# Forward pass of a conditioned network of feed-forward and mixer blocks

A Trainium2 kernel in Tile, and a series of changes to it. Each change is traced through the code, then its result is given.

The kernel keeps the residual `h` in SBUF and runs two feed-forward blocks, three mixers and two MLPs over it in sequence. `Stream` loads weight tiles in chunks of eight and splits each into high and low F32R parts, and `mm` sums three products per tile on the Tensor engine into a PSUM bank. `ada` fills the columns of `mod` one at a time on the Vector engine; `gain`, `shift` and `gate` read those columns. `Pre` scales the residual, gathers its squares, and lets `first` start the next block's projections before the normalisation factor is applied; `first_whole` runs after `stat`, on normalised rows. Order between engines comes from dependencies tracked on the tiles in the order in which the code writes and reads them.

## The inputs

The reference program's inputs, by name, type and shape:

~~~text
x: float32 [1, 256, 1024]
c: float32 [1, 1024]
w_ada: float32 [1, 1024, 9216]
b_ada: float32 [1, 9216]
norm_ffn1: float32 [1, 1024]
w_ffn1_up: float32 [1, 1024, 5632]
w_ffn1_down: float32 [1, 2816, 1024]
norm_mix: float32 [1, 1024]
w_in: float32 [1, 1024, 7712]
conv_a: float32 [1, 3, 512]
conv_dn: float32 [1, 5, 3072]
a_log_fwd: float32 [1, 8]
dt_bias_fwd: float32 [1, 8]
a_log_bwd: float32 [1, 8]
dt_bias_bwd: float32 [1, 8]
dn_norm: float32 [1, 128]
w_a_out: float32 [1, 512, 1024]
w_b_out: float32 [1, 1024, 1024]
w_out: float32 [1, 1024, 1024]
norm_ffn2: float32 [1, 1024]
w_ffn2_up: float32 [1, 1024, 5632]
w_ffn2_down: float32 [1, 2816, 1024]
norm_final: float32 [1024]
meta_2: float32 [16, 1024]
norm_g_2: float32 [2, 4, 1024]
mlp_w1_2: float32 [2, 1024, 4096]
mlp_w2_2: float32 [2, 4096, 1024]
ev_w_in_2: float32 [1, 1024, 2304]
ev_mu_2: float32 [1, 1792]
ev_w0_2: float32 [1, 512]
ev_w_up_2: float32 [1, 64, 512]
ev_a0_2: float32 [1, 512]
ev_a_up_2: float32 [1, 64, 512]
ev_g_up_2: float32 [1, 128, 512]
ev_k_k_2: float32 [1, 512]
ev_k_a_2: float32 [1, 512]
ev_r_k_2: float32 [1, 8, 64]
ev_ln_w_2: float32 [1, 512]
ev_ln_b_2: float32 [1, 512]
ev_pool_w_2: float32 [1, 4, 128, 128]
ev_pool_scale_2: float32 [1, 512]
ev_w_out_2: float32 [1, 1024, 1024]
od_w_in_2: float32 [1, 1024, 3072]
od_lambda_2: float32 [1, 4, 64]
od_subln_w_2: float32 [1, 128]
od_w_out_2: float32 [1, 1024, 1024]
~~~

## The kernel

This version passes the check below. Parts that the changes do not touch are left out, as marked.

~~~python
import math
from contextlib import ExitStack, contextmanager
import numpy as np
import concourse.bass as bass
import concourse.tile as tile
from concourse import mybir
F32 = mybir.dt.float32
F32R = mybir.dt.float32r
AF = mybir.ActivationFunctionType
ALU = mybir.AluOpType
PSUM = bass.MemoryType.PSUM
P = 128
D = 1024
KD = D // P
T1 = 256
NM = 16
T2 = T1 + NM
NFF = 22
NF2 = 32
CH = 8
EPS = 1e-6
GN_EPS = 64e-5
SUBLN_EPS = 1e-5
POOL_WINDOWS = (2, 4, 8, 16)
ROPE_THETA = 10000.0
DEC = math.exp(-0.5)
LAM_INIT = 0.8 - 0.6 * math.exp(-0.3)
BASE = 32
NB = P // BASE
class Layout:
    def __init__(self):
        self.at = {}
        self.n = 0
    def add(self, name, n):
        self.at[name] = (self.n, n)
        self.n += n
PAR = Layout()
# ... lines 38 to 44 left out
CON = Layout()
# ... lines 46 to 59 left out
def constants():
    out = [np.zeros((P, l.n), np.float32) for l in (CON, CO2, CO3)]
    def put(name, a):
        for l, t in zip((CON, CO2, CO3), out):
            if name in l.at:
                o, n = l.at[name]
                t[:, o : o + n] = a
# ... lines 67 to 78 left out
    ang = np.arange(T2, dtype=np.float32)[None, :] * np.tile(inv.astype(np.float32), 4)[:, None]
# ... lines 80 to 95 left out
class Net:
    def __init__(self, ctx, tc, A):
        self.tc, self.nc, self.A, self.ctx = tc, tc.nc, A, ctx
        nc = self.nc
        pool = lambda name, bufs, **kw: ctx.enter_context(tc.tile_pool(name=name, bufs=bufs, **kw))
# ... lines 101 to 107 left out
        self.ones = self.cp.tile([P, P], F32, name="ones")
# ... lines 109 to 113 left out
        self.mod = self.cp.tile([P, 72], F32, name="mod")
        self.par = self.cp.tile([P, PAR.n], F32, name="par")
        nc.scalar.dma_start(self.par, A["par"])
        self.con = self.cp.tile([P, CON.n], F32, name="con")
        self.h = self.ap.tile([P, KD, T2], F32, name="h")
        self.xh = self.ap.tile([P, KD, T2], F32R, name="xh")
        self.xl = self.ap.tile([P, KD, T2], F32R, name="xl")
    @contextmanager
    def pool(self, name, bufs=1, side=None):
        with self.tc.tile_pool(name=name, bufs=bufs, side=side, reuse_waits="tile") as p:
            yield p
    def hv(self, k, T):
        return self.h[:, k, T2 - T :]
    def P_(self, name, i=None, n=1):
        o, w = PAR.at[name]
        return self.par[:, o : o + w] if i is None else self.par[:, o + i : o + i + n]
    def C_(self, name):
        for l, t in ((CON, "con"), (CO2, "co2"), (CO3, "co3")):
            if name in l.at:
                o, w = l.at[name]
                return getattr(self, t)[:, o : o + w]
    def fill(self, v):
        if v not in self.epst:
            t = self.cp.tile([P, 1], F32, name=f"fill{len(self.epst)}")
# ... lines 138 to 140 left out
    def chain(self, ins):
        if self.last_act is not None:
            self.tc.add_manual_dep(
# ... lines 144 to 155 left out
    def load_const2(self):
        self.co2 = self.ctx.enter_context(self.pool("con2", 1, "right")).tile([P, CO2.n], F32, name="co2")
        self.nc.gpsimd.dma_start(self.co2, self.A["co2"])
    def lin(self, name):
        return self.pl.tile([P, 512], F32, name="pl")
    def aux(self, name=None):
        return self.pa.tile([P, 512], F32, name="pa")
    def stream(self, name):
        return Stream(self, self.A[name])
    def split(self, hi, lo, src):
        self.nc.scalar.copy(hi, src)
        self.nc.vector.tensor_tensor(lo, src, hi, op=ALU.subtract)
    def mm(self, ps, ws, t0, xh, xl, nk):
        mm = self.nc.tensor.matmul
        for k in range(nk):
            wh, wl = ws.get(t0 + k)
            mm(ps, wh, xh[:, k], start=(k == 0), stop=False)
            mm(ps, wh, xl[:, k], start=False, stop=False)
            mm(ps, wl, xh[:, k], start=False, stop=(k == nk - 1))
        if t0 + nk < ws.nt:
            ws.get(t0 + nk)
    def rsqrt(self, out, x, scale, eps):
        self.act(out, x, AF.Ln, bias=self.fill(eps), scale=scale)
        self.act(out, out, AF.Exp, scale=-0.5)
    def ada_init(self, bufs, parts=1, side=None):
        nc = self.nc
        self.ada_st = ExitStack()
        self.ada_parts = parts
        self.adap = self.ada_st.enter_context(self.pool("ada", bufs, side))
        self.cact = self.adap.tile([P, D], F32, name="cact", bufs=1)
        row = self.cact[:1]
        nc.sync.dma_start(row, self.A["c"])
        for o in (0, 512):
            ps = self.aux()
            nc.tensor.matmul(ps, self.ones[:1], row[:, o : o + 512], start=True, stop=True)
            self.act(self.cact[:, o : o + 512], ps, AF.Silu)
    def ada(self, blocks):
        nc, V = self.nc, self.nc.vector
        n = D // self.ada_parts
        for j in blocks:
            b = self.P_("b_ada", j)
            for i in range(self.ada_parts):
                q = slice(n * i, n * i + n)
                w = self.adap.tile([P, n], F32, name="adaw")
                nc.sync.dma_start(w, self.A["w_ada"][:, j, q])
                raw = self.tp.tile([P, 1], F32, name="adar", bufs=4)
                V.tensor_tensor_reduce(
                    out=w, in0=w, in1=self.cact[:, q], scale=1.0, scalar=0.0, op0=ALU.mult, op1=ALU.add, accum_out=raw,
                )
                V.tensor_tensor(self.mod[:, j : j + 1], raw, b, op=ALU.add)
                b = self.mod[:, j : j + 1]
    def some(self, late, per):
        self.owed += per
        n = int(self.owed)
        self.owed -= n
        self.ada(late[:n])
        del late[:n]
    def gain(self, name, i, ks=slice(0, KD)):
        if name not in self.gains:
            self.gains[name] = self.cp.tile([P, KD], F32, name=f"gain_{name}")
        o, a = 8 * (3 * i + 1), PAR.at[name][0]
        self.nc.vector.scalar_tensor_tensor(
            self.gains[name][:, ks], self.mod[:, o + ks.start : o + ks.stop], 1.0,
            self.par[:, a + ks.start : a + ks.stop], op0=ALU.add, op1=ALU.mult,
        )
        return self.gains[name]
    def shift(self, i):
        return self.mod[:, 3 * i * 8 : (3 * i + 1) * 8]
    def gate(self, i):
        return self.mod[:, (3 * i + 2) * 8 : (3 * i + 3) * 8]
    def run(self, x, meta, out):
        nc = self.nc
        self.ada_init(6)
        for k in range(0, KD, 2):
            nc.sync.dma_start(self.h[:, k : k + 2, NM:], x[:, k : k + 2])
        pre = Pre(self, T1, self.gains_of("norm_ffn1"), self.shift(0), burst=True)
        whole = self.adap.tile([P, KD, T1], F32, name="whole", bufs=1)
        for k in range(KD):
            pre.square(k, whole[:, k])
        pre.stat()
        ws = self.stream("up1")
        def ready(k):
            self.ada((8 + k, k))
            self.gain("norm_ffn1", 0, slice(k, k + 1))
        pre.first_whole(ws, 16, 0, whole, ready)
        nc.sync.dma_start(self.h[:, :, :NM], meta)
        nc.sync.dma_start(self.con, self.A["con"])
        mix = lambda _: Pre(self, T1, self.gains_of("norm_mix"), self.shift(1))
        late = [o + m for m in range(KD) for o in (16, 32, 24)]
        pre = self.ffn(pre, ws, "down1", 0, mix, late, 1.0, 2, "norm_mix")
        self.ada_st.close()
        pre = self.mixer1(pre)
        ws = self.stream("up2")
        pre.first(ws, 4, False)
        self.ada_init(2)
        pre = self.ffn(pre, ws, "down2", 2, lambda pool: FinalPre(self, pool, self.gain2(0, 0)), [*range(64, 72)], 0.5, 0)
        self.ada_st.close()
        self.load_const2()
        pre = self.mixer_even(pre)
        pre = self.mlp(pre, 0, "mlp1_0", "mlp2_0", lambda: Pre(self, T2, self.gain2(1, 0), burst=True))
        pre = self.mixer_odd(pre)
        self.mlp(pre, 1, "mlp1_1", "mlp2_1", None, out)
    def gains_of(self, name):
        if name not in self.gains:
            self.gains[name] = self.cp.tile([P, KD], F32, name=f"gain_{name}")
        return self.gains[name]
    def ffn(self, pre, ws, down, i, after, late, up, dn, norm=None):
        nc, T = self.nc, T1
        xh, xl = pre.normalize()
        with self.pool("ff") as hp:
            hh = hp.tile([P, NFF, T], F32R, name="hh")
            hl = hp.tile([P, NFF, T], F32R, name="hl")
            n0 = len(pre.ps)
            for j in range(NFF):
                s = hp.tile([P, T], F32, name="s", bufs=2)
                g = hp.tile([P, T], F32, name="g", bufs=2)
                if 2 * j < n0 and not pre.whole:
                    ba, bb = pre.scale(s, 2 * j), pre.scale(g, 2 * j + 1)
                    self.act(s, s, AF.Silu, bias=ba)
                    nc.vector.scalar_tensor_tensor(g, g, bb, s, op0=ALU.add, op1=ALU.mult)
                else:
                    if 2 * j < n0:
                        pa, pb = pre.ps[2 * j : 2 * j + 2]
                    else:
                        pa, pb = self.lin("pa"), self.lin("pb")
                        self.mm(pa[:, :T], ws, 16 * j, xh, xl, KD)
                        self.mm(pb[:, :T], ws, 16 * j + 8, xh, xl, KD)
                    self.act(s, pa[:, :T], AF.Silu)
                    nc.vector.tensor_tensor(g, pb[:, :T], s, op=ALU.mult)
                if 2 * j >= n0:
                    self.some(late, up)
                self.split(hh[:, j], hl[:, j], g)
            g2 = hp.tile([P, KD], F32, name="g2", bufs=1)
            gt = self.gate(i)
            ws = self.stream(down)
            nxt = None
            for m in range(KD):
                self.some(late, dn)
                nc.vector.tensor_scalar_mul(g2[:, m : m + 1], gt[:, m : m + 1], 0.5)
                if m == 0:
                    nxt = after(hp)
                ps = self.lin("pd")
                self.mm(ps[:, :T], ws, NFF * m, hh, hl, NFF)
                hm = self.hv(m, T)
                nc.vector.scalar_tensor_tensor(hm, ps[:, :T], g2[:, m : m + 1], hm, op0=ALU.mult, op1=ALU.add)
                if norm:
                    self.gain(norm, i + 1, slice(m, m + 1))
                nxt.feed(m)
            nxt.stat()
        return nxt
    def conv(self, y, ps, tile_, T):
        w = lambda i: self.P_("conv_dn", 5 * tile_ + i)
        self.nc.scalar.activation(y, ps, AF.Copy, scale=w(2))
        for i in (0, 1, 3, 4):
# ... lines 310 to 312 left out
    def mixer1(self, pre):
        nc, tc, T = self.nc, self.tc, T1
        V, S, G, PE = nc.vector, nc.scalar, nc.gpsimd, nc.tensor
        H = 8
        wk = self.stream("w_k")
        pre.first(wk, 4, False)
        xh, xl = pre.normalize()
        ident = self.C_("ident")
        o = CON.at["neg_f"][0]
        neg = self.con[:, o : o + 2 * P].rearrange("p (d o t) -> p d o t", d=2, o=1).to_broadcast([P, 2, 2, P])
        tri = (self.C_("tri_f"), self.C_("tri_b"))
        blocks = lambda ps, n: ps[:, : n * P].rearrange("p (a t) -> p a t", a=n)
        with ExitStack() as st:
            tmp, keep, side = ExitStack(), ExitStack(), ExitStack()
            mp = keep.enter_context(self.pool("mx"))
            vt = mp.tile([P, 2, 48], F32, name="vt")
            bd = mp.tile([P, 2, 16], F32, name="bd")
            bo = mp.tile([P, 16], F32, name="bo")
            nk = mp.tile([P, H, 2], F32, name="nk")
            nq = mp.tile([P, H, 2], F32, name="nq")
            A = mp.tile([P, 3, H, 2, P], F32, name="A")
            dq = mp.tile([P, H, 2, 3, P], F32, name="dq")
            kv = mp.tile([P, H, T], F32, name="kv")
            on = mp.tile([P, H, T], F32, name="on")
            Ua = mp.tile([P, 2, 2, H, P], F32, name="Ua")
            Ta = mp.tile([P, 2, 2, H, 2 * BASE], F32, name="Ta")
# ... lines 339 to 341 left out
            yah = yp.tile([P, 4, T], F32R, name="yah")
            yal = yp.tile([P, 4, T], F32R, name="yal")
# ... lines 344 to 349 left out
            for h in range(4):
                y = mt.tile([P, T], F32, name="kf")
# ... lines 352 to 361 left out
            s1 = self.dram.tile([2 * H * 2, P, BASE], F32, name="s1")
            fill = self.conv_branch(mt, xh, xl, yah, yal)
            for h4 in range(0, H, 4):
                self.act(kv[:, h4 : h4 + 4], kv[:, h4 : h4 + 4], AF.Silu)
                for h in range(h4, h4 + 4):
                    k = kv[:, h]
                    sq = mt.tile([P, T], F32, name="sqk")
# ... lines 369 to 372 left out
                    ln = mt.tile([P, 2], F32, name="ln")
                    self.act(ln, ps[:, 0:2], AF.Ln, bias=self.fill(EPS))
                    self.act(nk[:, h], ln, AF.Exp, scale=0.5)
                    bdh = mt.tile([P, 2, 2], F32, name="bdh")
                    V.tensor_tensor(bdh, bd[:, :, h::8], ln.rearrange("p (b o) -> p b o", o=1).to_broadcast([P, 2, 2]),
                                    op=ALU.subtract)
                    boh = mt.tile([P, 2], F32, name="boh")
# ... lines 380 to 413 left out
            for hp in range(H):
                raw = mt.tile([P, 2, T], F32, name="raw")
# ... lines 416 to 423 left out
                for e in range(2):
                    h = (2 * hp + e) % H
                    ps = self.aux()
                    if hp < H // 2:
                        sq = mt.tile([P, T], F32, name="sqq")
                        S.activation(sq, raw[:, e], AF.Square, scale=P * math.sqrt(EPS))
                        for b in range(2):
                            PE.matmul(ps[:, b : b + 1], sq[:, P * b : P * b + P], self.ones[:, 0:1], start=True, stop=True)
                        S.copy(nq[:, h], ps[:, 0:2])
                        ps = self.aux()
                        for b in range(2):
                            PE.matmul(ps[:, T * b : T * b + T], kv[:, h, P * b : P * b + P], raw[:, e], start=True, stop=True)
                        scores(dq[:, h], ps, dq[:, h])
                    else:
                        for b in range(2):
                            PE.transpose(ps[:, P * b : P * b + P], raw[:, e, P * b : P * b + P], ident)
                        for b in range(2):
                            S.activation(kv[:, h, P * b : P * b + P], ps[:, P * b : P * b + P], AF.Copy,
                                         scale=nk[:, h, b : b + 1])
            for _ in inv:
                pass
            tmp.close()
            side.close()
            m2 = side.enter_context(self.pool("mx2", 1, "right"))
            gs = m2.tile([P, 2 * KD, T], F32, name="gs")
            mt = tmp.enter_context(self.pool("m3", 3))
            self.ada_init(3, 2, "right")
            late = [*range(40, 64)]
            fill = self.gates(xh, xl, gs, on, late)
            def solve(h):
                yield from self.inverse(
                    mt, lambda d, k, r, c: A[r, 2 * k, h, d, c], lambda d, k, r, c: Ua[r, d, k, h, c],
                    lambda d, k, r, c: Ta[r, d, k, h, c], (0, 1), 2,
                )
                vtok = blocks(kv[:, h], 2)
                ys = mt.tile([P, 4, P], F32, name="ys")
                ps = self.aux()
                for d in range(2):
                    PE.matmul(ps[:, P * d : P * d + P], Ua[:, d, d, h], vtok[:, d], start=True, stop=True)
                S.copy(ys[:, 0::3], blocks(ps, 2))
                yield
                ps = self.aux()
                for d in range(2):
                    k = 1 - d
                    PE.matmul(ps[:, P * k : P * k + P], A[:, 1, h, d], ys[:, 3 * d], start=True, stop=True)
                V.tensor_tensor(vtok, vtok, blocks(ps, 2), op=ALU.subtract)
                yield
                ps = self.aux()
                for d in range(2):
                    PE.matmul(ps[:, P * d : P * d + P], Ua[:, d, 1 - d, h], vtok[:, 1 - d], start=True, stop=True)
                S.copy(ys[:, 1:3], blocks(ps, 2))
                yield
                po = self.aux()
                q = lambda d, lo, hi: dq[:, h, d, lo:hi].rearrange("p s t -> p (s t)")
                PE.matmul(po[:, :T], ys[:, 0], q(0, 0, 2), start=True, stop=False)
                PE.matmul(po[:, :T], ys[:, 3], q(1, 1, 3), start=False, stop=False)
                PE.matmul(po[:, P:T], ys[:, 1], q(0, 2, 3), start=False, stop=False)
                PE.matmul(po[:, :P], ys[:, 2], q(1, 0, 1), start=False, stop=True)
                sq = ys[:, 0:2].rearrange("p b t -> p (b t)")
                S.activation(sq, po[:, :T], AF.Square)
                yield
                ps = self.aux()
                PE.matmul(ps[:, :T], self.ones, sq, start=True, stop=False)
                for b in range(2):
                    o = slice(P * b, P * b + P)
                    PE.matmul(ps[:, o], nq[:, h, b : b + 1].to_broadcast([P, P]), ident, start=False, stop=b == 1)
                self.rsqrt(sq, ps[:, :T], 1.0 / P, EPS * P * EPS)
                V.scalar_tensor_tensor(sq, po[:, :T], self.P_("dn_norm"), sq, op0=ALU.mult, op1=ALU.mult)
                V.tensor_tensor(on[:, h], sq, on[:, h], op=ALU.mult)
# ... lines 493 to 495 left out
            for f in range(H):
                self.split(xh[:, f], xl[:, f], on[:, f])
            self.ada_st.close()
            tmp.close()
            keep.close()
            m1 = tmp.enter_context(self.pool("m4"))
            mh = m1.tile([P, KD, T], F32R, name="mh")
            ml = m1.tile([P, KD, T], F32R, name="ml")
            wa, wbs, wo = self.stream("w_a_out"), self.stream("w_b_out"), self.stream("w_out")
            for m in range(KD):
                pa = self.lin("pa")
                self.mm(pa[:, :T], wa, 4 * m, yah, yal, 4)
                V.tensor_tensor(gs[:, m], pa[:, :T], gs[:, m], op=ALU.mult)
            for m in range(KD):
                pb = self.lin("pb")
                self.mm(pb[:, :T], wbs, 8 * m, xh, xl, 8)
                V.tensor_tensor(gs[:, 8 + m], pb[:, :T], gs[:, 8 + m], op=ALU.mult)
                V.tensor_tensor(gs[:, m], gs[:, m], gs[:, 8 + m], op=ALU.add)
                self.split(mh[:, m], ml[:, m], gs[:, m])
            gt = self.gate(1)
            nxt = Pre(self, T, self.gain("norm_ffn2", 2), self.shift(2))
            for m in range(KD):
                ps = self.lin("po")
                self.mm(ps[:, :T], wo, 8 * m, mh, ml, KD)
                hm = self.hv(m, T)
                V.scalar_tensor_tensor(hm, ps[:, :T], gt[:, m : m + 1], hm, op0=ALU.mult, op1=ALU.add)
                nxt.feed(m)
            nxt.stat()
            tmp.close()
            side.close()
            return nxt
    def conv_branch(self, pool, xh, xl, yah, yal):
        nc, T = self.nc, T1
        V, S, G = nc.vector, nc.scalar, nc.gpsimd
        ws = self.stream("w_ca")
        for f in range(4):
            cv = pool.tile([P, T], F32, name="cv")
            ps, p2 = self.lin("ca"), self.lin("ca")
            self.mm(ps[:, :T], ws, (3 * f) * KD, xh, xl, KD)
            S.copy(cv, ps[:, :T])
            yield
            self.mm(p2[:, :T], ws, (3 * f + 1) * KD, xh, xl, KD)
            V.tensor_tensor(cv, p2[:, :T], cv, op=ALU.mult)
            yield
            y = pool.tile([P, T], F32, name="cy")
            w = lambda i: self.P_("conv_a", 3 * f + i)
            S.activation(y, cv, AF.Copy, scale=w(1))
            V.scalar_tensor_tensor(y[:, 1:], cv[:, : T - 1], w(0), y[:, 1:], op0=ALU.mult, op1=ALU.add)
# ... lines 544 to 548 left out
            yield
    def gates(self, xh, xl, gs, on, late):
        nc, T = self.nc, T1
        ws = self.stream("w_gz")
        for f in range(3 * KD):
            dst, g = (on, f) if f < KD else (gs, f - KD)
            ps = self.lin("gs")
            self.mm(ps[:, :T], ws, f * KD, xh, xl, KD)
            nc.scalar.copy(dst[:, g], ps[:, :T])
            if f % KD == KD - 1:
                x = dst[:, g - KD + 1 : g + 1]
                self.act(x, x, AF.Silu if f < KD else AF.Sigmoid)
            self.some(late, 1)
            yield
    def decays(self, mp, xh, xl, vt, bd, bo):
        nc, T, R = self.nc, T1, 48
        V, S, G, PE = nc.vector, nc.scalar, nc.gpsimd, nc.tensor
        wb = mp.tile([P, KD, 32], F32, name="wb")
        nc.sync.dma_start(wb, self.A["w_ba"])
        wbh = mp.tile([P, KD, P], F32R, name="wbh")
        wbl = mp.tile([P, KD, P], F32R, name="wbl")
        zero = mp.tile([P, KD, P], F32, name="zero")
# ... lines 571 to 582 left out
        sg = mp.tile([R, 1], F32, name="sg")
        G.memset(sg[:32], -1.0)
        G.memset(sg[32:], 1.0)
        co = mp.tile([R, 1], F32, name="co")
# ... lines 587 to 589 left out
        xb = mp.tile([R, T], F32, name="xb")
        S.activation(xb, ps[:R, :T], AF.Identity, bias=self.P_("dtb")[:R], scale=sg)
        ex = mp.tile([R, T], F32, name="ex")
# ... lines 593 to 614 left out
    def base_inverse(self, mp, s1, Ua, Ta):
        nc, H = self.nc, 8
        V, G = nc.vector, nc.gpsimd
        pb = mp.tile([P, BASE, BASE], F32, name="pb")
        s2 = self.dram.tile([2, 2 * H * 2, P, BASE], F32, name="s2")
# ... lines 620 to 624 left out
        pu = mp.tile([P, BASE, BASE], F32, name="pu")
        G.memset(pu, 0.0)
        G.memset(pu.rearrange("p r c -> p (r c)")[:, :: BASE + 1], 1.0)
        pt = mp.tile([P, BASE, BASE], F32, name="pt")
# ... lines 629 to 649 left out
    def inverse(self, mt, at, U, Tt, dirs, nk):
        nc = self.nc
        V, S, PE = nc.vector, nc.scalar, nc.tensor
        half = lambda b, n: slice(n * b, n * b + n)
        every = slice(0, nk)
        for n in (BASE, 2 * BASE):
            todo = [(d, *((g, g + 1) if d == 0 else (g + 1, g))) for d in dirs for g in range(0, P // n, 2)]
            two = lambda ps: ps[:, : nk * n].rearrange("p (k t) -> p k t", k=nk)
            ps = self.aux()
            for d, a, b in todo:
                ra, rb = half(a, n), half(b, n)
                ca = half(a % 2, n) if n == BASE else half(0, n)
                for k in range(nk):
                    PE.matmul(ps[rb, n * k : n * k + n], at(d, k, ra, rb), Tt(d, k, ra, ca), start=True, stop=True)
            Y = mt.tile([P, nk, 2 * BASE], F32, name="Y")
            if len(dirs) == 2:
                S.copy(Y[:, :, :n], two(ps))
            else:
                for d, a, b in todo:
                    rb = half(b, n)
                    S.copy(Y[rb, :, :n], two(ps[rb]))
            yield
            ps = self.aux()
            for d, a, b in todo:
                ra, rb = half(a, n), half(b, n)
                for k in range(nk):
                    PE.matmul(ps[ra, n * k : n * k + n], Y[rb, k, :n], U(d, k, rb, rb), start=True, stop=True)
            if n == BASE:
                p2 = self.aux()
                for d, a, b in todo:
                    rb = half(b, n)
                    for k in range(nk):
                        PE.matmul(p2[rb, n * k : n * k + n], U(d, k, rb, rb), Y[rb, k, :n], start=True, stop=True)
                for d, a, b in todo:
                    rb = half(b, n)
                    V.tensor_scalar_mul(Tt(d, every, rb, half(a % 2, n)), two(p2[rb]), -1.0)
            for d, a, b in todo:
                ra, rb = half(a, n), half(b, n)
                S.mul(U(d, every, ra, rb), two(ps[ra]), -1.0)
            yield
    def norm_g(self, i, j, k):
        return self.P_("norm_g", (4 * i + j) * 8 + k)
    def gain2(self, i, j):
        o, _ = PAR.at["norm_g"]
        return self.par[:, o + (4 * i + j) * 8 : o + (4 * i + j + 1) * 8]
    def post(self, pool, i, j, T, ws, xh, xl, nk, nxt, out=None, part=None):
        nc = self.nc
        m = pool.tile([P, KD, T], F32, name="m")
        st = Pre(self, T, None)
        for k in range(KD):
            ps = self.lin("po")
            sq = self.tp.tile([P, T2], F32, name="sq", bufs=2)[:, :T]
# ... lines 702 to 724 left out
    def mlp(self, pre, i, w1, w2, nxt, out=None):
        nc, T = self.nc, pre.T
        ws = self.stream(w1)
        pre.first(ws, 4)
        with self.pool("ml") as hp:
            xh, xl = pre.normalize()
            r2 = self.tp.tile([P, T2], F32, name="r2", bufs=1)[:, :T]
            nc.scalar.activation(r2, pre.r, AF.Square)
            hh = hp.tile([P, NF2, T], F32R, name="hh")
            hl = hp.tile([P, NF2, T], F32R, name="hl")
            for j in range(NF2):
                if j < 4:
                    ps = pre.ps[j]
                else:
                    ps = self.lin("p1")
                    self.mm(ps[:, :T], ws, KD * j, xh, xl, KD)
                r = hp.tile([P, T], F32, name="r", bufs=2)
                nc.scalar.activation(r, ps[:, :T], AF.Relu)
                nc.vector.scalar_tensor_tensor(r, ps[:, :T], 0.0, r, op0=ALU.max, op1=ALU.mult)
                if j < 4:
                    nc.vector.tensor_tensor(r, r, r2, op=ALU.mult)
                self.split(hh[:, j], hl[:, j], r)
            return self.post(hp, i, 3, T, self.stream(w2), hh, hl, NF2, nxt, out)
    def mixer_even(self, pre):
        nc, T = self.nc, T2
        V, S, G, PE = nc.vector, nc.scalar, nc.gpsimd, nc.tensor
        ws = self.stream("ev_w_in")
        pre.first(ws, 6, False)
        xh, xl = self.xh, self.xl
        ident, half = self.C_("ident"), self.C_("half")
        CK = ((0, NM), (NM, NM + P), (NM + P, T2))
        NQ = 4
        with ExitStack() as st:
            tmp, side = ExitStack(), ExitStack()
            mp = st.enter_context(self.pool("ev"))
            nmu = mp.tile([P, 14], F32, name="nmu")
            V.tensor_scalar(nmu, self.P_("mu"), -1.0, 1.0, op0=ALU.mult, op1=ALU.add)
            nka = mp.tile([P, NQ], F32, name="nka")
            V.tensor_scalar_mul(nka, self.P_("k_a"), -1.0)
            lr = mp.tile([P, 2, 512], F32, name="lr")
            nc.scalar.dma_start(lr[:, 0], self.A["ev_up"])
            nc.scalar.dma_start(lr[:, 1], self.A["ev_g_up"])
            pw = mp.tile([P, 4, P], F32, name="pw")
            nc.scalar.dma_start(pw, self.A["pool_w"])
            kr = mp.tile([P, NQ, 2, T], F32, name="kr")
            bk = mp.tile([P, NQ, 2, T], F32, name="bk")
            rk = mp.tile([P, NQ, T], F32, name="rk")
            kf = mp.tile([P, NQ, T], F32, name="kf")
            v = mp.tile([P, NQ, T], F32, name="v")
            wc = mp.tile([P, NQ, 2], F32, name="wc")
            A = mp.tile([P, 8, 2, P], F32, name="A")
            dpool = mp.tile([P, 4, T], F32, name="dpool")
            gd = mp.tile([P, T], F32, name="gd")
            og = mp.tile([P, NQ, T], F32, name="og")
            Ua = mp.tile([P, 8, 2, P], F32, name="Ua")
            Ta = mp.tile([P, 8, 2, 2 * BASE], F32, name="Ta")
            U0 = mp.tile([NM, 8, NM], F32, name="U0")
# ... lines 782 to 784 left out
            A0 = m2.tile([NM, 8, NM], F32, name="A0")
            inv = self.base_inverse2(m2, A, A0, Ua, Ta, U0)
            mt = tmp.enter_context(self.pool("et", 2))
            def col(c):
                if c < len(pre.ps):
                    y = mt.tile([P, T], F32, name="col")
# ... lines 791 to 798 left out
            wa = mt.tile([P, T], F32, name="wa", bufs=1)
            kt, kk, sq, sg, aa, iw = (mt.tile([P, NQ, T], F32, name=n, bufs=1) for n in ("kt", "kk", "sq", "sg", "aa", "iw"))
# ... lines 801 to 857 left out
            for p in range(NQ):
                r = mt.tile([P, T], F32, name="r")
# ... lines 860 to 866 left out
            M = mt.tile([P, 8, 2, 3, P], F32, name="M", bufs=1)
            M0 = mt.tile([NM, 8, 3, NM], F32, name="M0", bufs=1)
            vtok = mt.tile([P, 3, NQ, P], F32, name="vtok", bufs=1)
            bktok = mt.tile([P, 2, NQ, 2, P], F32, name="bktok", bufs=1)
            mask = self.C_("mask").rearrange("p (j t) -> p j t", j=3)
            def pooled(p):
                ps = col(14 + p)
                u = mt.tile([P, T], F32, name="u", bufs=2)
# ... lines 875 to 878 left out
                while k < win:
                    b = mt.tile([P, T], F32, name="sum", bufs=2)
# ... lines 881 to 884 left out
                t = mt.tile([P, NM], F32, name="t16", bufs=2)
# ... lines 886 to 941 left out
            def scan(p):
# ... lines 943 to 948 left out
                for i, (a, b) in enumerate(CK):
# ... lines 950 to 957 left out
                    x = mt.tile([P, P], F32, name="x")
# ... lines 959 to 966 left out
                    z = mt.tile([P, P], F32, name="z")
# ... lines 968 to 1013 left out
    def pool_out(self, mt, dpool, pw):
        nc, T = self.nc, T2
        for p in range(4):
# ... lines 1017 to 1020 left out
            z = mt.tile([P, T], F32, name="zp", bufs=1)
# ... lines 1022 to 1024 left out
    def base_inverse2(self, mp, A, A0, Ua, Ta, U0):
        nc = self.nc
        V, G = nc.vector, nc.gpsimd
        N = 8 * 2 * NB
        NP = N + 8
        s1 = self.dram.tile([16, P, BASE], F32, name="s3")
        s2 = self.dram.tile([2, 16, P, BASE], F32, name="s4")
        s5 = self.dram.tile([8, NM, NM], F32, name="s5")
        s6 = self.dram.tile([8, NM, NM], F32, name="s6")
        pb = mp.tile([P, BASE, BASE], F32, name="pb")
        pu = mp.tile([P, BASE, BASE], F32, name="pu")
        pt = mp.tile([P, BASE, BASE], F32, name="pt")
# ... lines 1037 to 1068 left out
    def mixer_odd(self, pre):
        nc, T = self.nc, T2
        V, S, G, PE = nc.vector, nc.scalar, nc.gpsimd, nc.tensor
        H = 8
# ... lines 1073 to 1076 left out
        with ExitStack() as st:
            mp = st.enter_context(self.pool("od"))
            mt = st.enter_context(self.pool("ot", 3))
            self.co3 = mp.tile([P, CO3.n], F32, name="co3")
            nc.gpsimd.dma_start(self.co3, self.A["co3"])
            lv = mp.tile([P, 4, 64], F32, name="lv")
            nc.scalar.dma_start(lv, self.A["od_lambda"].to_broadcast([P, 4, 64]))
            lam = mp.tile([P, 2], F32, name="lam")
# ... lines 1085 to 1088 left out
            nlam = mp.tile([P, 1], F32, name="nlam")
            V.tensor_tensor(nlam, lam[:, 1:2], lam[:, 0:1], op=ALU.subtract)
            V.tensor_scalar_add(nlam, nlam, -LAM_INIT)
            sw = mp.tile([P, 1], F32, name="sw")
            V.tensor_scalar_mul(sw, self.P_("subln"), 1.0 - LAM_INIT)
            oh = mp.tile([P, H, T1], F32R, name="oh")
            ol = mp.tile([P, H, T1], F32R, name="ol")
            CK = ((0, NM), (NM, NM + P), (NM + P, T2))
            def col(c, lo):
                t = mt.tile([P, T], F32, name="t")
# ... lines 1099 to 1105 left out
            def head(h):
                qk = []
                for e in range(2):
# ... lines 1109 to 1113 left out
                    x = mt.tile([P, T], F32, name=f"x{e}")
# ... lines 1115 to 1120 left out
                vt = mt.tile([P, 3, P], F32, name="vt")
# ... lines 1122 to 1127 left out
                aT = mt.tile([P, 3, T1], F32, name="aT")
                for i in range(2):
                    n = NM + P * (i + 1)
                    mx = mt.tile([P, 2], F32, name="mx")
                    sc = mt.tile([P, 2, T], F32, name="sc")
                    sm = mt.tile([P, 2], F32, name="sm")
# ... lines 1134 to 1159 left out
                sq = mt.tile([P, T1], F32, name="sqo")
# ... lines 1161 to 1169 left out
            return self.post(mo, 1, 1, T1, self.stream("od_w_out"), oh, ol, KD,
                             lambda: Pre(self, T1, self.gain2(1, 2), burst=True))
class Pre:
    def __init__(self, net, T, gain, shift=None, burst=False):
        self.net, self.T, self.gain, self.shift, self.burst = net, T, gain, shift, burst
        self.acc, self.sum, self.pool = None, None, net.tp
        self.N = T if shift is None else T + 2
        self.r = net.tp.tile([P, T2], F32, name="rr", bufs=1)[:, :T]
        self.ps, self.whole = [], False
    def feed(self, k):
        if self.shift is not None:
            self.shift_cols(k, k + 1)
        self.scaled(k)
        self.square(k)
    def scaled(self, k):
        net, h = self.net, self.net.hv(k, self.T)
        hi, lo = net.xh[:, k, : self.T], net.xl[:, k, : self.T]
        g = self.gain[:, k : k + 1]
        net.nc.scalar.activation(hi, h, AF.Copy, scale=g)
        net.nc.vector.scalar_tensor_tensor(lo, h, g, hi, op0=ALU.mult, op1=ALU.subtract)
    def shift_cols(self, a, b):
        net, q = self.net, slice(self.T, self.T + 2)
        s = self.shift[:, a:b].rearrange("p (k o) -> p k o", o=1).to_broadcast([P, b - a, 2])
        net.nc.scalar.copy(net.xh[:, a:b, q], s)
        net.nc.vector.tensor_tensor(net.xl[:, a:b, q], s, net.xh[:, a:b, q], op=ALU.subtract)
    def square(self, k, sq=None):
        net, nc, T = self.net, self.net.nc, self.T
        if sq is None:
            sq = net.tp.tile([P, T2], F32, name="sq", bufs=2)[:, :T]
        nc.scalar.activation(sq, net.hv(k, T), AF.Square)
        self.add(k, sq)
    def add(self, k, sq):
# ... lines 1202 to 1217 left out
        else:
            a = self.pool.tile([P, max(T2, sq.shape[1])], F32, name="sqa", bufs=2)[:, : sq.shape[1]]
            nc.gpsimd.tensor_tensor(a, self.acc, sq, op=ALU.add)
            self.acc = a
    def stat(self):
        self.net.rsqrt(self.r, self.sum, 1.0 / D, EPS)
    def first(self, ws, n, rows=True):
        net, N = self.net, self.N
        mm = net.nc.tensor.matmul
        self.ps = [net.lin("first") if c < 4 else net.aux() for c in range(n)]
        for i in range(KD * n):
            k, c = divmod(i, n) if rows else (i % KD, i // KD)
            xh, xl, ps = net.xh[:, k, :N], net.xl[:, k, :N], self.ps[c][:, :N]
            wh, wl = ws.get(i)
            mm(ps, wh, xh, start=(k == 0), stop=False)
            mm(ps, wh, xl, start=False, stop=False)
            mm(ps, wl, xh, start=False, stop=(k == KD - 1))
    def first_whole(self, ws, n, m, x, ready):
        net, T = self.net, self.T
        mm = net.nc.tensor.matmul
        banks = [net.lin("first") if c < 4 else net.aux() for c in range(n // 2)]
        self.ps = [banks[c // 2][:, T * (c % 2) : T * (c % 2) + T] for c in range(n)]
        self.whole = True
        for k in range(KD):
            ready(k)
            self.row(k, x[:, k])
            xh, xl = net.xh[:, k, :T], net.xl[:, k, :T]
            for c in range(n):
                ps, t = self.ps[c], n * k + c
                first, last = k + c % 2 == 0, k == KD - 1 and c % 2 == 1
                if c < n - m:
                    wh, wl = ws.get(t)
                    todo = (wh, xh), (wh, xl), (wl, xh)
                else:
                    todo = ((ws.raw(t), x[:, k]),)
                for i, (w, v) in enumerate(todo):
                    ins = mm(ps, w, v, start=first and i == 0, stop=last and i == len(todo) - 1)
                    if c % 2 and (k == 0 and i == 0 or last and i == len(todo) - 1):
                        net.tc.add_manual_dep(ins.ins, (opened if k == 0 else before).ins.name, mybir.DependencyInfo(
                            mybir.DependencyClass.NoSync, mybir.DependencyReason.DATA), reason="flags")
                    if i == 0:
                        opened = ins
                before = ins
        ws.get(n * KD)
    def scale(self, out, c):
        net, nc, ps = self.net, self.net.nc, self.ps[c]
# ... lines 1264 to 1266 left out
        b = net.tp.tile([P, 1], F32, name="bcol", bufs=8)
        nc.vector.tensor_copy(b, ps[:, self.T : self.T + 1])
        return b
    def row(self, k, keep=None):
        net, nc, T = self.net, self.net.nc, self.T
        t = net.tp.tile([P, T2], F32, name="un", bufs=2)[:, :T]
# ... lines 1273 to 1283 left out
    def normalize(self):
        for k in range(KD):
            if not self.whole:
                self.row(k)
        return self.net.xh[:, :, : self.T], self.net.xl[:, :, : self.T]
class FinalPre(Pre):
    def __init__(self, net, pool, gain):
# ... lines 1291 to 1293 left out
        self.r1 = net.tp.tile([P, T2], F32, name="rf", bufs=1)[:, :T1]
        self.both = net.cp.tile([P, KD], F32, name="gain_both")
        nc.vector.tensor_tensor(self.both, gain, net.P_("norm_final"), op=ALU.mult)
        self.r2 = net.tp.tile([P, T2], F32, name="r2", bufs=1)
    def meta(self):
# ... lines 1299 to 1304 left out
        sq = self.pool.tile([P, KD, NM], F32, name="sqm", bufs=1)
# ... lines 1306 to 1311 left out
    def feed(self, k):
        if k == 0:
            self.meta()
        net, nc, h = self.net, self.net.nc, self.net.hv(k, T1)
        hi, lo, g = net.xh[:, k, NM:], net.xl[:, k, NM:], self.both[:, k : k + 1]
        nc.scalar.activation(hi, h, AF.Copy, scale=g)
        nc.vector.scalar_tensor_tensor(lo, h, g, hi, op0=ALU.mult, op1=ALU.subtract)
        sq = self.pool.tile([P, 2 * T1], F32, name="sq2", bufs=2)
        nc.scalar.activation(sq[:, :T1], h, AF.Square)
        nc.scalar.activation(sq[:, T1:], h, AF.Square, scale=net.P_("norm_final", k))
        self.add(k, sq)
    def stat(self):
        net, V = self.net, self.net.nc.vector
        net.rsqrt(self.r1, self.sum[:, :T1], 1.0 / D, EPS)
        r2 = self.r2[:, NM:]
        V.tensor_tensor(r2, self.sum[:, T1:], self.r1, op=ALU.mult)
        V.tensor_tensor(r2, r2, self.r1, op=ALU.mult)
        net.rsqrt(r2, r2, 1.0 / D, EPS)
        V.tensor_tensor(self.r[:, NM:], self.r1, r2, op=ALU.mult)
    def normalize(self):
        net, nc = self.net, self.net.nc
        for k in range(KD):
            t = net.tp.tile([P, T2], F32, name="un", bufs=2)
            for q, g, r in ((slice(0, NM), self.gain, self.r2), (slice(NM, T2), self.both, self.r)):
                nc.vector.scalar_tensor_tensor(t[:, q], net.h[:, k, q], g[:, k : k + 1], r[:, q], op0=ALU.mult, op1=ALU.mult)
            net.split(net.xh[:, k], net.xl[:, k], t)
# ... lines 1338 to 1340 left out
class Stream:
    def __init__(self, net, ap):
        self.net, self.ap, self.nt, self.got, self.loaded = net, ap, ap.shape[1], {}, {}
    def raw(self, t):
        c = t // CH
        if c not in self.loaded:
            n = min(CH, self.nt - c * CH)
            r = self.net.wp.tile([P, CH, P], F32, name="wr")
# ... lines 1349 to 1351 left out
    def get(self, t):
        c = t // CH
        if c not in self.got:
            nc, wp = self.net.nc, self.net.wp
            self.raw(t)
            r, n = self.loaded.pop(c), min(CH, self.nt - c * CH)
            a = wp.tile([P, CH, P], F32R, name="wh")
            b = wp.tile([P, CH, P], F32R, name="wl")
            nc.scalar.copy(a[:, :n], r[:, :n])
            nc.vector.tensor_tensor(b[:, :n], r[:, :n], a[:, :n], op=ALU.subtract)
            self.got[c] = (a, b)
        a, b = self.got[c]
        return a[:, t % CH], b[:, t % CH]
def fm(a):
    t, f = a.shape
    return np.ascontiguousarray(a.T.reshape(f // P, P, t).transpose(1, 0, 2))
def tiles(w, order=None, first=0):
    k, m = w.shape
    t = w.reshape(k // P, P, m // P, P).transpose(1, 2, 0, 3)
    if order is not None:
        t = t[:, order]
    a, b = t[:, :first].transpose(0, 2, 1, 3), t[:, first:]
    return np.ascontiguousarray(np.concatenate([a.reshape(P, -1, P), b.reshape(P, -1, P)], 1))
def vec(v):
    return np.asarray(v).reshape(-1, P).T
def pack(i):
# ... lines 1378 to 1380 left out
    def put(name, v):
        o, n = PAR.at[name]
        par[: v.shape[0], o : o + n] = v
    for n in ("norm_ffn1", "norm_mix", "norm_ffn2"):
        put(n, vec(a[n][0]))
    put("norm_final", vec(a["norm_final"]))
# ... lines 1387 to 1398 left out
    out["w_ada"] = np.ascontiguousarray(a["w_ada"][0].T.reshape(72, P, D).transpose(1, 0, 2))
    up = [v for j in range(NFF) for v in (j, NFF + j)]
    put("norm_g", vec(a["norm_g_2"]))
    put("mu", vec(a["ev_mu_2"][0]))
# ... lines 1403 to 1405 left out
    out["meta"] = fm(a["meta_2"])
    ev = a["ev_w_in_2"][0]
    out["ev_w_in"] = tiles(ev, [12, 4, 5, 6, 7, 13, 8, 9, 10, 11, 0, 1, 2, 3, 14, 15, 16, 17])
    out["ev_up"] = np.concatenate([a["ev_w_up_2"][0], a["ev_a_up_2"][0]], 0)
    out["ev_g_up"] = a["ev_g_up_2"][0]
    out["pool_w"] = np.ascontiguousarray(a["ev_pool_w_2"][0].transpose(1, 0, 2))
    wo = a["ev_w_out_2"][0]
    out["ev_w_out"] = np.concatenate([tiles(wo[512:]), tiles(wo[:512])], 1)
    out["od_w_in"] = tiles(a["od_w_in_2"][0], [8 * e + h for h in range(8) for e in range(3)], 4)
    out["od_w_out"] = tiles(a["od_w_out_2"][0])
    out["od_lambda"] = a["od_lambda_2"]
    for i in range(2):
        out[f"mlp1_{i}"] = tiles(a["mlp_w1_2"][i], None, 4)
        out[f"mlp2_{i}"] = tiles(a["mlp_w2_2"][i])
    w = a["w_in"][0]
    ba = w[:, 5632:5664].reshape(KD, P, 32).transpose(1, 0, 2)
    out["w_ba"] = np.ascontiguousarray(ba)
    out["w_k"] = tiles(w[:, 2560:3584])
    out["w_qv"] = tiles(np.concatenate([w[:, 1536:2560], w[:, 3584:4608]], 1))
    out["w_ca"] = tiles(w[:, :1536], [v for f in range(4) for v in (4 + f, 8 + f, f)])
    out["w_gz"] = tiles(np.concatenate([w[:, 4608:5632], w[:, 5664:]], 1))
    out["w_a_out"], out["w_b_out"], out["w_out"] = (tiles(a[n][0]) for n in ("w_a_out", "w_b_out", "w_out"))
    for n in ("1", "2"):
        out[f"up{n}"] = tiles(a[f"w_ffn{n}_up"][0], up, 16 if n == "1" else 0)
        out[f"down{n}"] = tiles(a[f"w_ffn{n}_down"][0])
    return out
def kernel(**inputs):
# ... lines 1433 to 1437 left out
    for name, a in packed.items():
        a = np.ascontiguousarray(a)
        arrays[f"in_{name}_dram"] = a
        A[name] = nc.dram_tensor(f"in_{name}_dram", a.shape, mybir.dt.from_np(a.dtype), kind="ExternalInput").ap()
    out = nc.dram_tensor("out_0_dram", (P, KD, T1), F32, kind="ExternalOutput").ap()
# ... lines 1443 to 1449 left out
~~~

## The check

Each version is built for the chip and then run in the instruction-level simulator with its race detector on. The run must end, and the outputs must be finite and agree with the reference within bounds. A version can fail by a data race (a PSUM bank conflict among them), a semaphore race, a deadlock, NaN or inf, wrong values, a read of memory that it has not written, or a refusal by the build. The simulator fills memory that was never written with NaN and refuses most reads of bytes that still belong to an earlier tile. Tile gives a tile its slot at its first write; tiles of one tag take their slots in the order in which the code first writes them, while other ready work may be reordered; a deadlock over slots is found when the kernel is built.

## Change 1, to the kernel above

~~~diff
--- before.py
+++ after.py
@@ -246,7 +246,7 @@
         self.ada_st.close()
         pre = self.mixer1(pre)
         ws = self.stream("up2")
-        pre.first(ws, 4, False)
+        pre.first(ws, 4)
         self.ada_init(2)
         pre = self.ffn(pre, ws, "down2", 2, lambda pool: FinalPre(self, pool, self.gain2(0, 0)), [*range(64, 72)], 0.5, 0)
         self.ada_st.close()
@@ -749,7 +749,7 @@
         nc, T = self.nc, T2
         V, S, G, PE = nc.vector, nc.scalar, nc.gpsimd, nc.tensor
         ws = self.stream("ev_w_in")
-        pre.first(ws, 6, False)
+        pre.first(ws, 6)
         xh, xl = self.xh, self.xl
         ident, half = self.C_("ident"), self.C_("half")
         CK = ((0, NM), (NM, NM + P), (NM + P, T2))
@@ -1221,17 +1221,20 @@
             self.acc = a
     def stat(self):
         self.net.rsqrt(self.r, self.sum, 1.0 / D, EPS)
-    def first(self, ws, n, rows=True):
+    def first(self, ws, n, ready=None):
         net, N = self.net, self.N
         mm = net.nc.tensor.matmul
         self.ps = [net.lin("first") if c < 4 else net.aux() for c in range(n)]
-        for i in range(KD * n):
-            k, c = divmod(i, n) if rows else (i % KD, i // KD)
-            xh, xl, ps = net.xh[:, k, :N], net.xl[:, k, :N], self.ps[c][:, :N]
-            wh, wl = ws.get(i)
-            mm(ps, wh, xh, start=(k == 0), stop=False)
-            mm(ps, wh, xl, start=False, stop=False)
-            mm(ps, wl, xh, start=False, stop=(k == KD - 1))
+        for k in range(KD):
+            if ready:
+                ready(k)
+            xh, xl = net.xh[:, k, :N], net.xl[:, k, :N]
+            for c in range(n):
+                ps = self.ps[c][:, :N]
+                wh, wl = ws.get(n * k + c)
+                mm(ps, wh, xh, start=(k == 0), stop=False)
+                mm(ps, wh, xl, start=False, stop=False)
+                mm(ps, wl, xh, start=False, stop=(k == KD - 1))
     def first_whole(self, ws, n, m, x, ready):
         net, T = self.net, self.T
         mm = net.nc.tensor.matmul
@@ -1420,7 +1423,7 @@
     w = a["w_in"][0]
     ba = w[:, 5632:5664].reshape(KD, P, 32).transpose(1, 0, 2)
     out["w_ba"] = np.ascontiguousarray(ba)
-    out["w_k"] = tiles(w[:, 2560:3584])
+    out["w_k"] = tiles(w[:, 2560:3584], None, 4)
     out["w_qv"] = tiles(np.concatenate([w[:, 1536:2560], w[:, 3584:4608]], 1))
     out["w_ca"] = tiles(w[:, :1536], [v for f in range(4) for v in (4 + f, 8 + f, f)])
     out["w_gz"] = tiles(np.concatenate([w[:, 4608:5632], w[:, 5664:]], 1))
~~~

The change makes `first` always walk the tiles row by row, replaces its `rows` flag with an optional `ready` callback, and repacks `w_k` with a leading block of four. Two things are to be checked: whether `up2` and `ev_w_in` are packed so that tile `n * k + c` is the one `first` expects, and whether `mixer1`'s remaining `False` argument is harmless when bound to `ready`.

`tiles` with `first` at 0 leaves `a` empty, so tile t holds output column t // 8 and contraction block t % 8. `up2` is still packed with `16 if n == "1" else 0`, and `ev_w_in` is given no third argument. The new `first` fetches `ws.get(n * k + c)` and multiplies it with `net.xh[:, k, :N]` into `self.ps[c]`. For `up2`, k = 1 and c = 0 fetch tile 4, which is column 0, block 4, and multiply it with row 1. The equality 4k + c = 8c + k holds only at (0, 0) and (7, 3), so 30 of 32 tiles are misplaced. For `ev_w_in`, 6k + c = 8c + k holds only at (0, 0) and (7, 5), 2 of 48.

In `mixer1`, `pre.first(wk, 4, False)` binds `False` to `ready`, and `if ready:` skips the call. `w_k` is packed with 4, so tile 4k + c is column c, block k, and that place holds.

The four `up2` sums go into `hh` for j = 0 and 1, and `down2` spreads them over every residual column. All tiles are written, so the numbers are finite but wrong.

Verdict: it gives wrong values.

Result: the version gave wrong values.

~~~text
output 0 (1, 256, 1024): relative error 7.013e-01 (under 2e-2 is asked for); farthest at (0, 91, 757): 6.421411991119385 for -2.1863045692443848
~~~

## Change 2, to the kernel above

~~~diff
--- before.py
+++ after.py
@@ -241,12 +241,12 @@
         nc.sync.dma_start(self.h[:, :, :NM], meta)
         nc.sync.dma_start(self.con, self.A["con"])
         mix = lambda _: Pre(self, T1, self.gains_of("norm_mix"), self.shift(1))
-        late = [o + m for m in range(KD) for o in (16, 32, 24)]
+        late = [o + m for m in range(KD) for o in (16, 32, 24)] + [*range(40, 40)]
         pre = self.ffn(pre, ws, "down1", 0, mix, late, 1.0, 2, "norm_mix")
         self.ada_st.close()
         pre = self.mixer1(pre)
         ws = self.stream("up2")
-        pre.first(ws, 4, False)
+        pre.first(ws, 4)
         self.ada_init(2)
         pre = self.ffn(pre, ws, "down2", 2, lambda pool: FinalPre(self, pool, self.gain2(0, 0)), [*range(64, 72)], 0.5, 0)
         self.ada_st.close()
@@ -315,7 +315,7 @@
         V, S, G, PE = nc.vector, nc.scalar, nc.gpsimd, nc.tensor
         H = 8
         wk = self.stream("w_k")
-        pre.first(wk, 4, False)
+        pre.first(wk, 4)
         xh, xl = pre.normalize()
         ident = self.C_("ident")
         o = CON.at["neg_f"][0]
@@ -749,7 +749,7 @@
         nc, T = self.nc, T2
         V, S, G, PE = nc.vector, nc.scalar, nc.gpsimd, nc.tensor
         ws = self.stream("ev_w_in")
-        pre.first(ws, 6, False)
+        pre.first(ws, 6)
         xh, xl = self.xh, self.xl
         ident, half = self.C_("ident"), self.C_("half")
         CK = ((0, NM), (NM, NM + P), (NM + P, T2))
@@ -1221,17 +1221,20 @@
             self.acc = a
     def stat(self):
         self.net.rsqrt(self.r, self.sum, 1.0 / D, EPS)
-    def first(self, ws, n, rows=True):
+    def first(self, ws, n, ready=None):
         net, N = self.net, self.N
         mm = net.nc.tensor.matmul
         self.ps = [net.lin("first") if c < 4 else net.aux() for c in range(n)]
-        for i in range(KD * n):
-            k, c = divmod(i, n) if rows else (i % KD, i // KD)
-            xh, xl, ps = net.xh[:, k, :N], net.xl[:, k, :N], self.ps[c][:, :N]
-            wh, wl = ws.get(i)
-            mm(ps, wh, xh, start=(k == 0), stop=False)
-            mm(ps, wh, xl, start=False, stop=False)
-            mm(ps, wl, xh, start=False, stop=(k == KD - 1))
+        for k in range(KD):
+            if ready:
+                ready(k)
+            xh, xl = net.xh[:, k, :N], net.xl[:, k, :N]
+            for c in range(n):
+                ps = self.ps[c][:, :N]
+                wh, wl = ws.get(n * k + c)
+                mm(ps, wh, xh, start=(k == 0), stop=False)
+                mm(ps, wh, xl, start=False, stop=False)
+                mm(ps, wl, xh, start=False, stop=(k == KD - 1))
     def first_whole(self, ws, n, m, x, ready):
         net, T = self.net, self.T
         mm = net.nc.tensor.matmul
@@ -1405,7 +1408,7 @@
     put("subln", vec(a["od_subln_w_2"][0]))
     out["meta"] = fm(a["meta_2"])
     ev = a["ev_w_in_2"][0]
-    out["ev_w_in"] = tiles(ev, [12, 4, 5, 6, 7, 13, 8, 9, 10, 11, 0, 1, 2, 3, 14, 15, 16, 17])
+    out["ev_w_in"] = tiles(ev, [12, 4, 5, 6, 7, 13, 8, 9, 10, 11, 0, 1, 2, 3, 14, 15, 16, 17], 6)
     out["ev_up"] = np.concatenate([a["ev_w_up_2"][0], a["ev_a_up_2"][0]], 0)
     out["ev_g_up"] = a["ev_g_up_2"][0]
     out["pool_w"] = np.ascontiguousarray(a["ev_pool_w_2"][0].transpose(1, 0, 2))
@@ -1420,13 +1423,13 @@
     w = a["w_in"][0]
     ba = w[:, 5632:5664].reshape(KD, P, 32).transpose(1, 0, 2)
     out["w_ba"] = np.ascontiguousarray(ba)
-    out["w_k"] = tiles(w[:, 2560:3584])
+    out["w_k"] = tiles(w[:, 2560:3584], None, 4)
     out["w_qv"] = tiles(np.concatenate([w[:, 1536:2560], w[:, 3584:4608]], 1))
     out["w_ca"] = tiles(w[:, :1536], [v for f in range(4) for v in (4 + f, 8 + f, f)])
     out["w_gz"] = tiles(np.concatenate([w[:, 4608:5632], w[:, 5664:]], 1))
     out["w_a_out"], out["w_b_out"], out["w_out"] = (tiles(a[n][0]) for n in ("w_a_out", "w_b_out", "w_out"))
     for n in ("1", "2"):
-        out[f"up{n}"] = tiles(a[f"w_ffn{n}_up"][0], up, 16 if n == "1" else 0)
+        out[f"up{n}"] = tiles(a[f"w_ffn{n}_up"][0], up, 16 if n == "1" else 4)
         out[f"down{n}"] = tiles(a[f"w_ffn{n}_down"][0])
     return out
 def kernel(**inputs):
~~~

The change makes `first` always walk tiles row by row with an optional `ready` callback, and repacks `w_k`, `up2` and `ev_w_in` with leading blocks. Two things are to be checked: whether each stream's leading block size equals the `n` its `first` call passes, and whether the four to six accumulation groups open together in `self.ps` keep their partial sums apart until each stops.

`tiles` builds its leading part with `t[:, :first].transpose(0, 2, 1, 3)`, so tile first * k + c is column c, contraction block k. `first` fetches `ws.get(n * k + c)`. The sizes are 4 for `w_k` against `pre.first(wk, 4)`, 4 for `up2` against `pre.first(ws, 4)`, and 6 for `ev_w_in` against `pre.first(ws, 6)`. Past the leading part, tile 8 * column + k keeps its index: `ffn` resumes `up2` at `16 * j` with j = 2, tile 32, which is column 4. Every fetch meets its own weight.

`self.lin` and `self.aux` each give `[P, 512]` F32, 2048 bytes per partition, one whole bank. `first` takes four of the former and at most two of the latter, while `first_whole` holds four of each. N is at most T2 = 272, inside 512.

The Trainium skill, "PSUM — Partial Sum Buffer", says that a group's first matmul clears the written bits of its own bank only. Each group starts once, at `k == 0`, in a bank no other group uses, so its 24 products accumulate undisturbed until k = 7.

Verdict: it passes the check.

Result: the version passed the check.

## Change 3, on top of change 2

~~~diff
--- before.py
+++ after.py
@@ -221,8 +221,12 @@
         return self.gains[name]
     def shift(self, i):
         return self.mod[:, 3 * i * 8 : (3 * i + 1) * 8]
-    def gate(self, i):
-        return self.mod[:, (3 * i + 2) * 8 : (3 * i + 3) * 8]
+    def gate(self, i, f):
+        if f == 1.0:
+            return self.mod[:, (3 * i + 2) * 8 : (3 * i + 3) * 8]
+        g = self.cp.tile([P, KD], F32, name=f"gate{i}")
+        self.nc.vector.tensor_scalar_mul(g, self.mod[:, (3 * i + 2) * 8 : (3 * i + 3) * 8], f)
+        return g
     def run(self, x, meta, out):
         nc = self.nc
         self.ada_init(6)
@@ -237,19 +241,16 @@
         def ready(k):
             self.ada((8 + k, k))
             self.gain("norm_ffn1", 0, slice(k, k + 1))
-        pre.first_whole(ws, 16, 0, whole, ready)
+        pre.first_whole(ws, 16, 16, whole, ready)
         nc.sync.dma_start(self.h[:, :, :NM], meta)
         nc.sync.dma_start(self.con, self.A["con"])
-        mix = lambda _: Pre(self, T1, self.gains_of("norm_mix"), self.shift(1))
-        late = [o + m for m in range(KD) for o in (16, 32, 24)] + [*range(40, 40)]
-        pre = self.ffn(pre, ws, "down1", 0, mix, late, 1.0, 2, "norm_mix")
+        mix = lambda _: Pre(self, T1, self.gain("norm_mix", 1), self.shift(1))
+        pre = self.ffn(pre, ws, "down1", 0, mix, [*range(16, 56)], 1.34, 2)
         self.ada_st.close()
         pre = self.mixer1(pre)
         ws = self.stream("up2")
         pre.first(ws, 4)
-        self.ada_init(2)
-        pre = self.ffn(pre, ws, "down2", 2, lambda pool: FinalPre(self, pool, self.gain2(0, 0)), [*range(64, 72)], 0.5, 0)
-        self.ada_st.close()
+        pre = self.ffn(pre, ws, "down2", 2, lambda pool: FinalPre(self, pool, self.gain2(0, 0)), [], 0, 0)
         self.load_const2()
         pre = self.mixer_even(pre)
         pre = self.mlp(pre, 0, "mlp1_0", "mlp2_0", lambda: Pre(self, T2, self.gain2(1, 0), burst=True))
@@ -259,7 +260,7 @@
         if name not in self.gains:
             self.gains[name] = self.cp.tile([P, KD], F32, name=f"gain_{name}")
         return self.gains[name]
-    def ffn(self, pre, ws, down, i, after, late, up, dn, norm=None):
+    def ffn(self, pre, ws, down, i, after, late, up, dn):
         nc, T = self.nc, T1
         xh, xl = pre.normalize()
         with self.pool("ff") as hp:
@@ -285,21 +286,17 @@
                 if 2 * j >= n0:
                     self.some(late, up)
                 self.split(hh[:, j], hl[:, j], g)
-            g2 = hp.tile([P, KD], F32, name="g2", bufs=1)
-            gt = self.gate(i)
+            gt = self.gate(i, 0.5)
             ws = self.stream(down)
             nxt = None
             for m in range(KD):
                 self.some(late, dn)
-                nc.vector.tensor_scalar_mul(g2[:, m : m + 1], gt[:, m : m + 1], 0.5)
                 if m == 0:
                     nxt = after(hp)
                 ps = self.lin("pd")
                 self.mm(ps[:, :T], ws, NFF * m, hh, hl, NFF)
                 hm = self.hv(m, T)
-                nc.vector.scalar_tensor_tensor(hm, ps[:, :T], g2[:, m : m + 1], hm, op0=ALU.mult, op1=ALU.add)
-                if norm:
-                    self.gain(norm, i + 1, slice(m, m + 1))
+                nc.vector.scalar_tensor_tensor(hm, ps[:, :T], gt[:, m : m + 1], hm, op0=ALU.mult, op1=ALU.add)
                 nxt.feed(m)
             nxt.stat()
         return nxt
@@ -448,7 +445,7 @@
             gs = m2.tile([P, 2 * KD, T], F32, name="gs")
             mt = tmp.enter_context(self.pool("m3", 3))
             self.ada_init(3, 2, "right")
-            late = [*range(40, 64)]
+            late = [*range(56, 72)]
             fill = self.gates(xh, xl, gs, on, late)
             def solve(h):
                 yield from self.inverse(
@@ -486,7 +483,7 @@
                 PE.matmul(ps[:, :T], self.ones, sq, start=True, stop=False)
                 for b in range(2):
                     o = slice(P * b, P * b + P)
-                    PE.matmul(ps[:, o], nq[:, h, b : b + 1].to_broadcast([P, P]), ident, start=False, stop=b == 1)
+                    PE.matmul(ps[:, o], nq[:, h, b : b + 1].to_broadcast([P, P]), ident, start=False, stop=True)
                 self.rsqrt(sq, ps[:, :T], 1.0 / P, EPS * P * EPS)
                 V.scalar_tensor_tensor(sq, po[:, :T], self.P_("dn_norm"), sq, op0=ALU.mult, op1=ALU.mult)
                 V.tensor_tensor(on[:, h], sq, on[:, h], op=ALU.mult)
@@ -512,7 +509,7 @@
                 V.tensor_tensor(gs[:, 8 + m], pb[:, :T], gs[:, 8 + m], op=ALU.mult)
                 V.tensor_tensor(gs[:, m], gs[:, m], gs[:, 8 + m], op=ALU.add)
                 self.split(mh[:, m], ml[:, m], gs[:, m])
-            gt = self.gate(1)
+            gt = self.gate(1, 1.0)
             nxt = Pre(self, T, self.gain("norm_ffn2", 2), self.shift(2))
             for m in range(KD):
                 ps = self.lin("po")
@@ -1177,8 +1174,8 @@
         self.r = net.tp.tile([P, T2], F32, name="rr", bufs=1)[:, :T]
         self.ps, self.whole = [], False
     def feed(self, k):
-        if self.shift is not None:
-            self.shift_cols(k, k + 1)
+        if k == 0 and self.shift is not None:
+            self.shift_cols(0, KD)
         self.scaled(k)
         self.square(k)
     def scaled(self, k):
~~~

The change runs `first_whole` entirely on raw F32 weights, computes gates, `norm_mix` gain and shift columns whole rather than per column, and reschedules the `ada` blocks. Two things are to be checked: whether `ada` has written every `mod` column before `gain`, `gate` or `shift_cols` reads it, and whether the raw path's `wr` tiles and normalized `whole` rows yield complete sums in `self.ps`.

`ready` calls `self.ada((8 + k, k))` before its `gain`, so `norm_ffn1` reads written columns. The first `ffn` takes `[*range(16, 56)]` in ascending order. `n0` is 16, so `self.some(late, up)` runs for j = 8 to 21: 14 calls at 1.34 add 18.76 blocks, columns 16 to 33, which covers `gate(0, 0.5)`. At `m == 0`, `self.some(late, dn)` adds 2, columns 34 and 35. Then `after(hp)` calls `self.gain("norm_mix", 1)`: `o` is 32, and the default `ks` reads columns 32 to 39 of `self.mod`. Columns 36 to 39 are written at m = 1 and 2, after this read in the code, so the read meets four unwritten columns.

A second fault lies later: the call makes 34 blocks, up to column 49, and `mixer1` starts at 56, so `shift(2)` lacks 50 to 55. `mixer1` follows this `ffn`, so `gain` is met first.

In `first_whole`, n - m is 0, so each (k, c) issues one raw matmul. Each bank starts once, at k = 0 on its even half, and stops once, on its odd half at k = 7; those flags hold.

Verdict: it reads memory that it has not written, or goes out of bounds.

Result: the version read memory that it had not written, or went out of bounds.

~~~text
RuntimeError: Attempt to read data for sbuf tensor mod_77 (id: 7) accessed memory that's partially uninitialized
~~~

## Change 4, on top of change 2

~~~diff
--- before.py
+++ after.py
@@ -221,8 +221,12 @@
         return self.gains[name]
     def shift(self, i):
         return self.mod[:, 3 * i * 8 : (3 * i + 1) * 8]
-    def gate(self, i):
-        return self.mod[:, (3 * i + 2) * 8 : (3 * i + 3) * 8]
+    def gate(self, i, f):
+        if f == 1.0:
+            return self.mod[:, (3 * i + 2) * 8 : (3 * i + 3) * 8]
+        g = self.cp.tile([P, KD], F32, name=f"gate{i}")
+        self.nc.vector.tensor_scalar_mul(g, self.mod[:, (3 * i + 2) * 8 : (3 * i + 3) * 8], f)
+        return g
     def run(self, x, meta, out):
         nc = self.nc
         self.ada_init(6)
@@ -240,16 +244,13 @@
         pre.first_whole(ws, 16, 0, whole, ready)
         nc.sync.dma_start(self.h[:, :, :NM], meta)
         nc.sync.dma_start(self.con, self.A["con"])
-        mix = lambda _: Pre(self, T1, self.gains_of("norm_mix"), self.shift(1))
-        late = [o + m for m in range(KD) for o in (16, 32, 24)] + [*range(40, 40)]
-        pre = self.ffn(pre, ws, "down1", 0, mix, late, 1.0, 2, "norm_mix")
+        mix = lambda _: Pre(self, T1, self.gain("norm_mix", 1), self.shift(1))
+        pre = self.ffn(pre, ws, "down1", 0, mix, [*range(16, 56)], 1.34, 2)
         self.ada_st.close()
         pre = self.mixer1(pre)
         ws = self.stream("up2")
         pre.first(ws, 4)
-        self.ada_init(2)
-        pre = self.ffn(pre, ws, "down2", 2, lambda pool: FinalPre(self, pool, self.gain2(0, 0)), [*range(64, 72)], 0.5, 0)
-        self.ada_st.close()
+        pre = self.ffn(pre, ws, "down2", 2, lambda pool: FinalPre(self, pool, self.gain2(0, 0)), [], 0, 0)
         self.load_const2()
         pre = self.mixer_even(pre)
         pre = self.mlp(pre, 0, "mlp1_0", "mlp2_0", lambda: Pre(self, T2, self.gain2(1, 0), burst=True))
@@ -259,7 +260,7 @@
         if name not in self.gains:
             self.gains[name] = self.cp.tile([P, KD], F32, name=f"gain_{name}")
         return self.gains[name]
-    def ffn(self, pre, ws, down, i, after, late, up, dn, norm=None):
+    def ffn(self, pre, ws, down, i, after, late, up, dn):
         nc, T = self.nc, T1
         xh, xl = pre.normalize()
         with self.pool("ff") as hp:
@@ -285,21 +286,17 @@
                 if 2 * j >= n0:
                     self.some(late, up)
                 self.split(hh[:, j], hl[:, j], g)
-            g2 = hp.tile([P, KD], F32, name="g2", bufs=1)
-            gt = self.gate(i)
+            gt = self.gate(i, 0.5)
             ws = self.stream(down)
             nxt = None
             for m in range(KD):
                 self.some(late, dn)
-                nc.vector.tensor_scalar_mul(g2[:, m : m + 1], gt[:, m : m + 1], 0.5)
                 if m == 0:
                     nxt = after(hp)
                 ps = self.lin("pd")
                 self.mm(ps[:, :T], ws, NFF * m, hh, hl, NFF)
                 hm = self.hv(m, T)
-                nc.vector.scalar_tensor_tensor(hm, ps[:, :T], g2[:, m : m + 1], hm, op0=ALU.mult, op1=ALU.add)
-                if norm:
-                    self.gain(norm, i + 1, slice(m, m + 1))
+                nc.vector.scalar_tensor_tensor(hm, ps[:, :T], gt[:, m : m + 1], hm, op0=ALU.mult, op1=ALU.add)
                 nxt.feed(m)
             nxt.stat()
         return nxt
@@ -448,7 +445,7 @@
             gs = m2.tile([P, 2 * KD, T], F32, name="gs")
             mt = tmp.enter_context(self.pool("m3", 3))
             self.ada_init(3, 2, "right")
-            late = [*range(40, 64)]
+            late = [*range(56, 72)]
             fill = self.gates(xh, xl, gs, on, late)
             def solve(h):
                 yield from self.inverse(
@@ -486,7 +483,7 @@
                 PE.matmul(ps[:, :T], self.ones, sq, start=True, stop=False)
                 for b in range(2):
                     o = slice(P * b, P * b + P)
-                    PE.matmul(ps[:, o], nq[:, h, b : b + 1].to_broadcast([P, P]), ident, start=False, stop=b == 1)
+                    PE.matmul(ps[:, o], nq[:, h, b : b + 1].to_broadcast([P, P]), ident, start=False, stop=True)
                 self.rsqrt(sq, ps[:, :T], 1.0 / P, EPS * P * EPS)
                 V.scalar_tensor_tensor(sq, po[:, :T], self.P_("dn_norm"), sq, op0=ALU.mult, op1=ALU.mult)
                 V.tensor_tensor(on[:, h], sq, on[:, h], op=ALU.mult)
@@ -512,7 +509,7 @@
                 V.tensor_tensor(gs[:, 8 + m], pb[:, :T], gs[:, 8 + m], op=ALU.mult)
                 V.tensor_tensor(gs[:, m], gs[:, m], gs[:, 8 + m], op=ALU.add)
                 self.split(mh[:, m], ml[:, m], gs[:, m])
-            gt = self.gate(1)
+            gt = self.gate(1, 1.0)
             nxt = Pre(self, T, self.gain("norm_ffn2", 2), self.shift(2))
             for m in range(KD):
                 ps = self.lin("po")
~~~

The change computes the halved gates and the `norm_mix` gain whole instead of column by column, and schedules the `ada` blocks from 16 on in the first `ffn` and `mixer1`. Two things are to be checked: whether `mod` columns 32 to 39 are written when `gain("norm_mix", 1)` runs at `m == 0`, and whether the two `late` lists, at their rates, produce every column that `shift(2)` later reads.

`self.gain("norm_mix", 1)` has `o` = 8 * 4 = 32 and the default `ks`, so it reads `mod` columns 32 to 39 in one instruction. Its call stands in `mix`, which `ffn` runs through `nxt = after(hp)` at `m == 0`. Until then, `self.some(late, up)` has run for j = 8 to 21, because `n0` is 16: 14 calls at 1.34 make 18.76. One `self.some(late, dn)` adds 2, for 20.76. `late` is `[*range(16, 56)]`, so 20 blocks are columns 16 to 35. Column 39 is the 24th block; 36 and 37 are written at m = 1, 38 and 39 at m = 2. Those writes follow the read in the code and are ordered behind it, so `gain` reads four columns nobody has written.

The two lists leave a second hole. Over eight m the first `ffn` makes 18 + 16 = 34 blocks, ending at column 49, and `mixer1` takes `[*range(56, 72)]`. `shift(2)` spans 48 to 55, so 50 to 55 are never written, and `nxt.feed(2)` in `mixer1` would read column 50. `mixer1` comes after this `ffn`, so the read in `gain` is met first.

Verdict: it reads memory that it has not written, or goes out of bounds.

Result: the version read memory that it had not written, or went out of bounds.

~~~text
RuntimeError: Attempt to read data for sbuf tensor mod_77 (id: 7) accessed memory that's partially uninitialized
~~~
